# A change to a kernel

A Trainium2 kernel in Tile. Each change is traced through the code before it is run; then its result is given, and at the end why.

## The inputs

From the reference program:

~~~python
D_MODEL = 1024
BATCH = 1
SEQ = 512
DEPTH = 2
DN_HEADS = 4
DN_HEAD_DIM = 128
DN_WIDTH = DN_HEADS * DN_HEAD_DIM
DN_CONV = 4
DN_CHUNK = 64
SWA_HEADS = 8
SWA_HEAD_DIM = 64
SWA_WIDTH = SWA_HEADS * SWA_HEAD_DIM
DILATED_CONFIGS = ((128, 1), (512, 4), (2048, 16))
ATTN_BLOCK = 128
ROPE_THETA = 500000.0
ROPE_DIM = SWA_HEAD_DIM // 4
D_MIX = DN_WIDTH + SWA_WIDTH
IN_SPLITS = (3 * DN_WIDTH, DN_WIDTH, DN_HEADS, DN_HEADS, SWA_WIDTH, SWA_WIDTH, SWA_WIDTH)
IN_WIDTH = sum(IN_SPLITS)
D_FF = 2816
FFN_CONV = 3
NORM_EPS = 1e-6
kernel_name = "hymba_style_deltanet_dilated_swa_convglu"
_drawn_inputs = setup_inputs
def setup_inputs(seed: int = 0) -> dict:
    key = jax.random.key(seed)
    ks = jax.random.split(key, 16)
    f32 = jnp.float32
    def normal(k, shape, scale):
        return jax.random.normal(k, shape, f32) * scale
    def gain(k, shape):
        return 1.0 + 0.02 * jax.random.normal(k, shape, f32)
    x = normal(ks[0], (BATCH, SEQ, D_MODEL), 1.0)
    pre_mix_norm = gain(ks[1], (DEPTH, D_MODEL))
    w_in = normal(ks[2], (DEPTH, D_MODEL, IN_WIDTH), D_MODEL ** -0.5)
    dn_conv = normal(ks[3], (DEPTH, DN_CONV, 3 * DN_WIDTH), DN_CONV ** -0.5)
    dn_a_log = jnp.log(jax.random.uniform(ks[4], (DEPTH, DN_HEADS), f32, 1.0, 16.0))
    dt = jnp.exp(jax.random.uniform(ks[5], (DEPTH, DN_HEADS), f32, math.log(1e-3), math.log(1e-1)))
    dn_dt_bias = dt + jnp.log(-jnp.expm1(-dt))
    dn_out_norm = gain(ks[6], (DEPTH, DN_HEAD_DIM))
    w_out = normal(ks[7], (DEPTH, D_MIX, D_MODEL), D_MIX ** -0.5)
    post_mix_norm = gain(ks[8], (DEPTH, D_MODEL))
    pre_ffn_norm = gain(ks[9], (DEPTH, D_MODEL))
    ffn_up = normal(ks[10], (DEPTH, D_MODEL, 2 * D_FF), D_MODEL ** -0.5)
    ffn_conv = normal(ks[11], (DEPTH, FFN_CONV, 2 * D_FF), FFN_CONV ** -0.5)
    ffn_conv_bias = normal(ks[12], (DEPTH, 2 * D_FF), 0.02)
    ffn_down = normal(ks[13], (DEPTH, D_FF, D_MODEL), D_FF ** -0.5)
    post_ffn_norm = gain(ks[14], (DEPTH, D_MODEL))
    return {"x": x, "pre_mix_norm": pre_mix_norm, "w_in": w_in, "dn_conv": dn_conv,
            "dn_a_log": dn_a_log, "dn_dt_bias": dn_dt_bias, "dn_out_norm": dn_out_norm,
            "w_out": w_out, "post_mix_norm": post_mix_norm, "pre_ffn_norm": pre_ffn_norm,
            "ffn_up": ffn_up, "ffn_conv": ffn_conv, "ffn_conv_bias": ffn_conv_bias,
            "ffn_down": ffn_down, "post_ffn_norm": post_ffn_norm}
def setup_inputs(seed=0):
    import zlib
    import numpy as np
    out = dict(_drawn_inputs(seed))
    spreads = {}
    factors = {'post_ffn_norm': 3.162}
    for name, (base, spread) in spreads.items():
        noise = np.random.default_rng([zlib.crc32(name.encode()), seed]).standard_normal(out[name].shape)
        drawn = base * np.exp(spread * noise) if base else spread * noise
        out[name] = __import__('jax').numpy.asarray(drawn.astype(out[name].dtype))
    for name, factor in factors.items():
        out[name] = (out[name] * factor).astype(out[name].dtype)
    return out
~~~

## The kernel

This version passes the check below. Parts that the changes do not touch are left out, as marked.

~~~python
import math
from contextlib import ExitStack
import numpy as np
import concourse.bass as bass
import concourse.tile as tile
from concourse import mybir
from concourse._compat import with_exitstack
F32 = mybir.dt.float32
F32R = mybir.dt.float32r
AF = mybir.ActivationFunctionType
ALU = mybir.AluOpType
AX = mybir.AxisListType
PSUM = bass.MemoryType.PSUM
DRAM = bass.MemoryType.DRAM
P = 128
S = 512
D = 1024
KD = D // P
DEPTH = 2
NH = 4
NC = S // P
AH = 8
DH = 64
DFF = 2816
KF = DFF // P
EPS = 1e-6
HALVES = ((0, 256), (256, 512))
FULL = ((0, 512),)
CM = ("k", "v", "q", "z")
TM = ("bq", "bk", "bv")
ORDER = ("k", "v", "bq", "bk", "bv", "q", "z")
C_ID, C_U, C_M, C_COS, C_SIN, C_ONE, C_BD, C_EV, C_OD = 0, 128, 256, 512, 576, 640, 641, 655, 658
C_W = 664
V_PM, V_QM, V_PF, V_QF, V_DC, V_FC, V_FB = 0, 8, 16, 24, 32, 80, 212
V_NX, V_ON = 256, 264
V_W = 265
LOG = []
class _Sched:
    def __init__(self):
        self.t = 0.0
        self.free = {"dve": 0.0, "act": 0.0, "pool": 0.0}
        self.jobs = []
        self.n = 0
        self.slots = {}
        self.flags = {}
    def spawn(self, gen, prio=1, at=0.0):
        self.jobs.append([prio, self.n, max(self.t, at), gen])
        self.n += 1
        self.jobs.sort(key=lambda j: (j[0], j[1]))
# ... lines 50 to 62 left out
    def op(self, eng, cost, after=0.0):
        start = max(self.free[eng], self.t, after)
        self.free[eng] = start + cost
        LOG.append((eng, self.t, start, start + cost))
        return start + cost + 0.1
    def idle(self, engs, most):
        end = self.t + most
        while True:
            eng = min(engs, key=lambda e: self.free[e])
            if self.free[eng] <= self.t or self.t >= end:
                return eng
            yield min(self.free[eng], end)
    def get(self, key, n):
        s = self.slots.setdefault(key, [0.0] * n)
        while not s:
            yield self.t + 0.2
        at = min(s)
        s.remove(at)
        if at > self.t:
            yield at
    def put(self, key, at):
        self.slots[key].append(at)
    def set(self, flag, at=None):
        self.flags[flag] = self.t if at is None else at
    def wait(self, *flags):
        for f in flags:
            while f not in self.flags:
                yield self.t + 0.2
            if self.flags[f] > self.t:
                yield self.flags[f]
@with_exitstack
def kernel_body(ctx: ExitStack, tc: tile.TileContext, xT, w_ab, w_cm, w_tm, w_o, w_up, w_dn,
# ... lines 95 to 97 left out
    cp = ctx.enter_context(tc.tile_pool(name="cp", bufs=1))
    wp = ctx.enter_context(tc.tile_pool(name="wp", bufs=4))
    hp = ctx.enter_context(tc.tile_pool(name="hp", bufs=1))
    sp = ctx.enter_context(tc.tile_pool(name="sp", bufs=1))
    xp = ctx.enter_context(tc.tile_pool(name="xp", bufs=1))
    kp = ctx.enter_context(tc.tile_pool(name="kp", bufs=1))
    pg = ctx.enter_context(tc.tile_pool(name="pg", bufs=4, space=PSUM))
    dp = ctx.enter_context(tc.tile_pool(name="dp", bufs=1, space=DRAM))
    ctx.enter_context(tc.manual_schedule())
    sc = _Sched()
    def mm(ps, lhsT, rhs, start, stop):
        n = rhs.free_size()
        if rhs.dtype == F32R:
            sc.t += n / 2400.0 if n >= 256 else 0.107
        else:
            sc.t += max(0.214 if lhsT.free_size() > 64 else 0.11, n / 600.0)
        pe.matmul(ps, lhsT, rhs, start=start, stop=stop)
        import sys as _s; _f=_s._getframe(1); _f=_f.f_back if _f.f_code.co_name in ("mm3",) else _f; LOG.append(("pe", sc.t, sc.t, sc.t, _f.f_code.co_name+":"+str(_f.f_lineno), n, str(rhs.dtype)))
    def transposes(dst, srcs):
        for i, s in enumerate(srcs):
            sc.t += 0.109
            pe.transpose(dst[:, i * P:(i + 1) * P], s, ident)
    def act(out_, in_, func, after=0.0, **kw):
        ptr = sum(1 for k in ("scale", "bias") if k in kw and not isinstance(kw[k], float))
        nc.scalar.activation(out_, in_, func, **kw)
        return sc.op("act", 0.1 + out_.free_size() * 8.3e-4 + 0.09 * ptr, after)
    def tt(out_, a, b, op, after=0.0, eng="dve"):
        (nc.vector if eng == "dve" else nc.gpsimd).tensor_tensor(out_, a, b, op=op)
        n = out_.free_size()
        return sc.op(eng, 0.07 + n * 1.05e-3 if eng == "dve" else 0.18 + n * 2.07e-3, after)
    def ts(out_, a, s1, s2, op0, op1=None, after=0.0, eng="dve"):
        e = nc.vector if eng == "dve" else nc.gpsimd
        if op1 is None:
            e.tensor_scalar(out_, a, s1, None, op0=op0)
        else:
            e.tensor_scalar(out_, a, s1, s2, op0=op0, op1=op1)
        n = out_.free_size()
        return sc.op(eng, 0.07 + n * 1.0e-3 if eng == "dve" else 0.17 + n * 8.5e-4, after)
    def stt(out_, a, s, b, op0, op1, after=0.0):
        nc.vector.scalar_tensor_tensor(out_, a, s, b, op0=op0, op1=op1)
        return sc.op("dve", 0.07 + out_.free_size() * 1.05e-3, after)
    def red(out_, a, after=0.0):
        nc.vector.tensor_reduce(out_, a, axis=AX.X, op=ALU.add)
        return sc.op("dve", 0.07 + a.free_size() * 1.05e-3, after)
    def vcopy(out_, a, after=0.0):
        nc.vector.tensor_copy(out_, a)
        return sc.op("dve", 0.07 + out_.free_size() * 1.0e-3, after)
    def recip(out_, a, after=0.0):
        nc.vector.reciprocal(out_, a)
        return sc.op("dve", 0.07 + out_.free_size() * 6.4e-3, after)
    BUFS = {"A": 2, "B": 2, "C": 2, "sq": 2, "acc": 1, "acc2": 1, "vh": 1, "rs": 1}
    PB = {"g": 4, "s": 3, "o": 1}
    def work(tag, cols=512, dt=F32):
        return kp.tile([P, cols], dt, tag=tag, bufs=BUFS[tag], name=tag)
    def wget(tag, cols=512):
        yield from sc.get(tag, BUFS[tag])
        return work(tag, cols)
    def psum(tag):
        return pg.tile([P, 512], F32, tag=tag, bufs=PB[tag], name="ps" + tag)
    def pget(tag):
        yield from sc.get("ps" + tag, PB[tag])
        return psum(tag)
    def pput(tag, at):
        sc.put("ps" + tag, at)
    def v4(ap):
        return ap.rearrange("p (a b) -> p a b", a=4)
    def bc(ap, n=P):
        return ap.unsqueeze(2).to_broadcast(list(ap.shape) + [n])
    cc = cp.tile([P, C_W], F32, name="cc")
    ident = cc[:, C_ID:C_ID + P]
    utri = cc[:, C_U:C_U + P]
    one = cc[:, C_ONE:C_ONE + 1]
    mhalf = cp.tile([P, 16], F32, name="mhalf")
    nc.gpsimd.memset(mhalf, -0.5)
    table = [None]
    def tables(name):
        if table[0] != name:
            table[0] = name
            nc.scalar.preload_act_table_set(name)
            sc.op("act", 1.28)
    T_EXP, T_SILU, T_GELU = "exp_and_others", "silu_and_others", "gelu_apprx_tanh_and_others"
# ... lines 179 to 189 left out
    RAW, HL = 2, 4
    wraw, wunit = {}, {}
    wst = {"take": 0}
    def load(u, at):
        src, cols = wseq[u]
        raw = wp.tile([P, 1024], F32, tag="raw", bufs=RAW, name="raw")
        sync.dma_start(raw[:, :cols], src)
        wraw[u] = raw
        sc.set(("raw", u), at)
    def loader():
        sc.slots["raw"] = []
        for u in range(RAW, len(wseq)):
            yield from sc.get("raw", RAW)
            load(u, sc.t + 3.2)
            if u == RAW:
                sync.dma_start(cc, cst)
    def splitter():
        for u, (src, cols) in enumerate(wseq):
# ... lines 208 to 210 left out
            hi = wp.tile([P, 1024], F32R, tag="hi", bufs=HL, name="whi")
            lo = wp.tile([P, 1024], F32R, tag="lo", bufs=HL, name="wlo")
# ... lines 213 to 217 left out
            else:
                eng = "dve" if sc.free["dve"] < max(sc.free["pool"], sc.t) + 1.1 else "pool"
            r = tt(lo[:, :cols], raw[:, :cols], hi[:, :cols].bitcast(F32), ALU.subtract, eng=eng)
            wunit[u] = (hi, lo)
            sc.put("raw", r)
            sc.set(("wu", u), r)
    def take():
        u = wst["take"]
        wst["take"] += 1
        yield from sc.wait(("wu", u))
        return wunit.pop(u)
    def free(n=1):
        for _ in range(n):
            sc.put("wu", sc.t)
    def mm3(ps, wh, wl, xh, xl, first, last):
        mm(ps, wh, xh, first, False)
        mm(ps, wh, xl, False, False)
        mm(ps, wl, xh, False, last)
    def mmk(ps, unit, k, x, seg, first, last):
        hi, lo = unit
        t0, t1 = seg
        xh, xl = x
        mm3(ps[:, t0:t1], hi[:, k * P:(k + 1) * P], lo[:, k * P:(k + 1) * P], xh[:, t0:t1], xl[:, t0:t1],
            first, last)
    xt = [xp.tile([P, 2, S], F32, tag=f"x{j}", name=f"xt{j}") for j in range(4)]
    def xs(m):
        return xt[m // 2][:, m % 2]
    def load_vec(l):
        v = cp.tile([P, V_W], F32, tag="vv", bufs=1, name="vv")
        r = cp.tile([P, 8], F32, tag="rc", bufs=1, name="rc")
        sync.dma_start(v, vec[l])
        sync.dma_start(r, rowc[l])
        return v, r
    def load_ab(l):
        wa = kp.tile([P, KD, 8], F32, tag="wa", bufs=1, name="wa")
        sync.dma_start(wa, w_ab[l])
        return wa
    def split_ab(wa):
        was = kp.tile([P, KD, 16], F32R, tag="was", bufs=1, name="was")
        r = act(was[:, :, 0:8], wa, AF.Copy)
        yield r
        tt(was[:, :, 8:16], wa, was[:, :, 0:8].bitcast(F32), ALU.subtract, after=r)
        return was
    vv, rc = load_vec(0)
# ... lines 262 to 267 left out
    def row_rstd(acc, seg, dst, tok):
        t0, t1 = seg
        c0, c1 = t0 // P, t1 // P
        ps = yield from pget("o")
        for c in range(c0, c1):
            mm(ps[:, c:c + 1], acc[:, c * P:(c + 1) * P], one, True, True)
        r = ts(tok[:, c0:c1], ps[:, c0:c1], 1.0 / D, EPS, ALU.mult, ALU.add)
        yield r
# ... lines 276 to 278 left out
        for c in range(c0, c1):
            mm(ps[:, c * P:(c + 1) * P], tok[:, c:c + 1].to_broadcast([P, P]), ident, True, True)
        r = act(dst[:, t0:t1], ps[:, t0:t1], AF.Copy)
        pput("o", r)
        return r
    def new_hx():
        g = [hp.tile([P, 4, 2, S], F32R, tag=f"h{j}", name=f"hx{j}") for j in range(2)]
        HG[0] = g
        return [g[m // 4][:, m % 4] for m in range(KD)]
    def hl(tiles):
        return lambda kt: (tiles[kt][:, 0], tiles[kt][:, 1])
    def scale_split(key, m, seg, hx, gain, acc2, after):
        t0, t1 = seg
        x = xs(m)[:, t0:t1]
        hi = hx[m][:, 0, t0:t1]
        r = act(hi, x, AF.Identity, scale=gain, after=after)
        if key != "in":
            sc.spawn(square_sum(key, m, seg, acc2), 0)
        yield r
        r = stt(hx[m][:, 1, t0:t1], x, gain, hi.bitcast(F32), ALU.mult, ALU.subtract, after=r)
        sc.set(("hx", key, m, t0), r)
        if key == "in":
# ... lines 301 to 315 left out
    def reserve(n):
        u0 = wst["take"]
        wst["take"] += n
        return list(range(u0, u0 + n))
    def ready_at(flag):
        return sc.flags.get(flag, 1e9) <= sc.t
    def lead(key, pss, units, rhs, seg, last, extra=None):
        n = len(units)
        left = [(i, kt) for i in range(n) for kt in range(KD)]
        if extra is not None:
            left = left[:KD] + [(n, kt) for kt in range(KD)] + left[KD:]
        while left:
# ... lines 328 to 337 left out
            else:
                mmk(pss[i], wunit[units[i]], kt, rhs(kt), seg, len(mine) == KD, len(mine) == 1)
                if last and len(mine) == 1:
                    wunit.pop(units[i])
                    free()
            yield
    def out_rows(key, nt, rhs, nk, post, pre, dst, wait_rhs=None, flags=None):
# ... lines 345 to 362 left out
        def done(m, ps):
            if m < 6:
                yield from sc.get("ABC"[m % 3], 2)
                hw[m] = work("ABC"[m % 3])
            else:
                hw[m] = ps
            sc.spawn(evac(m, ps), 0)
# ... lines 370 to 388 left out
            for m0 in range(3):
                yield from done(m0, pss[m0])
            m0 = 3
        for m in range(m0, full):
            ps = yield from pget("g")
            for kt in range(nk):
                if wait_rhs is not None and m == 0:
                    yield from wait_rhs(kt)
                if kt % 8 == 0:
                    u = yield from take()
                mmk(ps, u, kt % 8, rhs(kt), FULL[0], kt == 0, kt == nk - 1)
                if kt % 8 == 7 or kt == nk - 1:
                    free()
                yield
            yield from done(m, ps)
        us = []
        for _ in range(nt * ((nk + 7) // 8)):
            u = yield from take()
            us.append(u)
        yield from sc.get("rs", 1)
        rs = work("rs")
        hx = acc2 = None
        if pre is not None:
            yield from sc.get("acc2", 1)
            acc2 = work("acc2")
            hx = new_hx()
        left = {"m": 16}
        def row(m, seg, tail, after):
            t0, t1 = seg
            x = xs(m)[:, t0:t1]
            r = rs[:, t0:t1]
            if m < 6:
                h = hw[m][:, t0:t1]
                d = tt(h, h, r, ALU.mult, after=after)
            else:
                h = yield from wget("vh")
                h = h[:, t0:t1]
                src = tail[m] if m in tail else hw[m]
                d = stt(h, src[:, t0:t1], vv[:, post + m:post + m + 1], r, ALU.mult, ALU.mult, after=after)
            yield d
            d = tt(x, x, h, ALU.add, after=d, eng="pool" if m in (2, 5) else "dve")
            if m >= 6:
                sc.put("vh", d)
            if m in tail or (m == 6 and t0):
                pput("g", d)
            if m < 6 and t0:
                sc.put("ABC"[m % 3], d)
            yield d
            if pre is None:
                sync.dma_start(dst[:, m, t0:t1], x)
            else:
                yield from scale_split(key, m, seg, hx, vv[:, pre + m:pre + m + 1], acc2, d)
            left["m"] -= 1
        def tail_sum(m, ps, seg):
            t0, t1 = seg
            yield sc.t + 0.1
            sq = yield from wget("vh")
            r = act(sq[:, t0:t1], ps[:, t0:t1], AF.Square)
            yield r
            yield from sc.wait(*[(key, "sum", j) for j in range(full)])
            r = tt(acc[:, t0:t1], acc[:, t0:t1], sq[:, t0:t1], ALU.add, after=r)
            sc.put("vh", r)
            sc.set((key, "tail", m, t0), r)
        def chain(seg, tail):
            t0, t1 = seg
            yield from sc.wait(*[(key, "tail", m, t0) for m in tail])
            yield sc.t + 0.1
            r = yield from row_rstd(acc, seg, rs, kp.tile([P, 4], F32, tag="rtp", bufs=2, name="rtp"))
            yield r
            for m in range(KD):
                sc.spawn(row(m, seg, tail, r), 0, at=r + 0.6 * m)
            if t0:
                sc.put("acc", r)
                while left["m"]:
                    yield sc.t + 0.2
                sc.set((key, "out"))
        nu = (nk + 7) // 8
        for seg in HALVES:
            tail = {}
            for i, m in enumerate(range(full, 8)):
                ps = yield from pget("g")
                tail[m] = ps
                for kt in range(nk):
                    mmk(ps, us[i * nu + kt // 8], kt % 8, rhs(kt), seg, kt == 0, kt == nk - 1)
                    if seg[0] and (kt % 8 == 7 or kt == nk - 1):
                        free()
                    yield
                sc.spawn(tail_sum(m, ps, seg), 0)
            sc.spawn(chain(seg, tail), 0)
        return hx, acc2, rs
    def pre_rstd(key, acc2, seg, rs, rt):
        yield from sc.wait(*[("sq", key, m, seg[0]) for m in range(KD)])
        r = yield from row_rstd(acc2, seg, rs, rt)
        sc.set(("rs", key, seg[0]), r)
        if seg[1] == S:
            sc.put("acc2", r)
    def conv_first(y, u, taps, bias, after):
        kw = {} if bias is None else {"bias": bias}
        return act(y, u, AF.Identity, scale=taps[-1], after=after, **kw)
    def conv_rest(y, u, taps, after):
        r = after
        for j in range(len(taps) - 1):
            s = len(taps) - 1 - j
            r = stt(y[:, s:], u[:, :S - s], taps[j], y[:, s:], ALU.mult, ALU.add, after=r)
        return r
    def tok_sumsq(src, dst):
        sq = yield from wget("sq")
        r = act(sq, src, AF.Square)
        yield r
        r = red(dst, v4(sq), after=r)
        sc.put("sq", r)
        return r
    def next_ab(l):
        wa = load_ab(l)
        yield sc.t + 4.0
        wab[l] = yield from split_ab(wa)
    wab = {}
    def mixer(l, key, hx, acc2, rs, segs):
        rhs = hl(hx)
        was = wab[l]
        pab = yield from pget("g")
        pss = []
        for _ in range(3):
            p_ = yield from pget("s")
            pss.append(p_)
        us = reserve(3)
        def ab_rows(kt, seg, first, last):
            t0, t1 = seg
            for j in range(2):
                mm(pab[0:16, t0:t1], was[:, kt], rhs(kt)[j][:, t0:t1], first and j == 0, last and j == 1)
        rt = kp.tile([P, 4], F32, tag="rt", bufs=1, name="rt")
        for seg in segs:
            yield from lead(key, pss, us, rhs, seg, seg is segs[-1], ab_rows)
            sc.spawn(pre_rstd(key, acc2, seg, rs, rt), 0)
        if l == 0:
            xd = xT
        else:
            yield from sc.wait(((l - 1, "f"), "out"))
            xd = dp.tile([P, KD, S], F32, name="xspill")
            for j in range(4):
                sync.dma_start(xd[:, 2 * j:2 * j + 2], xt[j])
        def small(name, cols=4):
            return kp.tile([P, 4, cols], F32, tag="dn_" + name, bufs=1, name="dn_" + name)
        qraw = sp.tile([P, 4, S], F32, tag="s0", name="qraw")
        kd = sp.tile([P, 4, 4, P], F32, tag="s1", name="kd")
        kT = sp.tile([P, 4, S], F32, tag="s2", name="kT")
        vb = sp.tile([P, 4, 4, P], F32, tag="s3", name="vb")
        e = sp.tile([P, 4, 4, P], F32, tag="s4", name="edec")
        xiT = sp.tile([P, 4, 4, P], F32, tag="s5", name="xiT")
        am = sp.tile([P, 4, 4, P], F32, tag="s6", name="am")
        xi = sp.tile([P, 4, 4, P], F32, tag="s7", name="xi")
        bT = [sp.tile([P, 4, S], F32, tag=f"s{8 + i}", name=f"bT{i}") for i in range(2)]
        bv = sp.tile([P, 4, S], F32, tag="s10", name="bv")
        beta, g, t1, t2, t3, gc, eg, kds, dc, beg, rq, dk, br2, vsc = (small(x) for x in (
            "beta", "g", "t1", "t2", "t3", "gc", "eg", "kds", "dc", "beg", "rq", "dk", "br2", "vsc"))
        ea = kp.tile([P, 4], F32, tag="dn_ea", bufs=1, name="dn_ea")
        ab = small("ab", 8)
        zt = []
        def K(*a):
            return (l,) + a
        ready = [("rs", key, s_[0]) for s_ in segs] + [("vec", l)]
        def gates():
            ps = yield from pget("o")
            abr = yield from wget("C")
            r = vcopy(abr[0:16], pab[0:16])
            pput("g", r)
            yield r
            for c in range(NC):
                sc.t += 0.1
                pe.transpose(ps[:, c * 16:(c + 1) * 16], abr[0:16, c * P:(c + 1) * P], ident[0:16, 0:16])
            pv = ps[:, 0:64].rearrange("p (c k) -> p c k", c=4)
            vcopy(ab, pv[:, :, 8:16])
            r = tt(ab, pv[:, :, 0:8], ab, ALU.add)
            pput("o", r)
            sc.put("C", r)
            yield from sc.wait(*ready)
            r = tt(ab, ab, bc(rt, 8), ALU.mult)
            b, a = ab[:, :, 0:4], ab[:, :, 4:8]
            tables(T_EXP)
            act(ea, rc[:, 0:4], AF.Exp)
            rb = act(beta, b, AF.Exp, scale=-1.0, after=r)
            tt(g, a, rc[:, 4:8].unsqueeze(1).to_broadcast([P, 4, 4]), ALU.add)
            r = stt(t1, g, -1.0, g, ALU.mult, ALU.min)
            r = act(t1, t1, AF.Exp, after=r)
            yield r
            ts(beta, beta, 1.0, None, ALU.add, after=rb)
            recip(beta, beta)
            ts(t2, t1, 2.0, None, ALU.add)
            recip(t2, t2)
            tt(t1, t1, t2, ALU.mult)
            tt(t2, t1, t1, ALU.mult)
            r = ts(t3, t2, 1.0 / 15, None, ALU.mult)
            for k in (13, 11, 9, 7, 5, 3):
                r = stt(t3, t3, 1.0 / k, t2, ALU.add, ALU.mult, after=r)
            stt(t3, t3, 1.0, t1, ALU.add, ALU.mult)
            ts(g, g, 0.0, None, ALU.max)
            stt(g, t3, 2.0, g, ALU.mult, ALU.add)
            r = stt(g, g, -1.0, ea.unsqueeze(1).to_broadcast([P, 4, 4]), ALU.mult, ALU.mult)
            yield r + 1.0
            ps = yield from pget("o")
            mm(ps[:, 0:16], utri, g.rearrange("p a b -> p (a b)"), True, True)
            r = vcopy(gc, ps[:, 0:16].rearrange("p (a b) -> p a b", a=4))
            pput("o", r)
            r = act(eg, gc, AF.Exp, after=r)
            sc.set(K("eg"), r)
        def decays():
            for c in range(NC):
                ps = yield from pget("o")
                for h in range(NH):
                    mm(ps[:, h * P:(h + 1) * P], g[:, c, h:h + 1].to_broadcast([P, P]), utri, True, True)
                pv = v4(ps)
                last = pv[:, :, P - 1]
                act(dc[:, c], last, AF.Exp)
                tt(kds[:, c], last, gc[:, c], ALU.subtract)
                r = tt(e[:, c], pv, bc(gc[:, c]), ALU.subtract)
                pput("o", r)
                act(kds[:, c], kds[:, c], AF.Exp)
                r = act(e[:, c], e[:, c], AF.Abs, after=r)
                r = act(e[:, c], e[:, c], AF.Exp, scale=-1.0, after=r)
                yield
            sc.set(K("gates"), r)
        def conv(kind, h, ps, ptag):
            yield from sc.wait(*ready)
            m = 4 * CM.index(kind) + h
            if kind == "z":
                yield from sc.wait(*[K("x", c) for c in range(NC)])
                if not zt:
                    zt.append(sp.tile([P, 4, S], F32, tag="s6", name="zt"))
                r = tt(zt[0][:, h], ps, rs, ALU.mult)
                pput(ptag, r)
            else:
                u = yield from wget("A")
                r = tt(u, ps, rs, ALU.mult)
                pput(ptag, r)
                yield r
                dst = {"k": kT, "v": vb, "q": qraw}[kind][:, h]
                y = dst.rearrange("p c t -> p (c t)") if kind == "v" else dst
                taps = [vv[:, V_DC + 4 * m + j:V_DC + 4 * m + j + 1] for j in range(4)]
                r = conv_first(y, u, taps, None, r)
                yield r
                r = conv_rest(y, u, taps, r)
                sc.put("A", r)
            sc.set(K("cv", kind, h), r)
        def silu(kind, heads=range(NH)):
            if heads[0]:
                yield from sc.wait(K("exps"))
                tables(T_SILU)
            yield from sc.wait(K("eg" if kind == "k" else "gates"), *[K("cv", kind, h) for h in heads])
            t = {"k": kT, "v": vb, "q": qraw}[kind] if kind != "z" else zt[0]
            t = t[:, heads[0]:heads[-1] + 1]
            tables(T_SILU)
            r = act(t, t, AF.Silu)
            if kind != "z":
                tables(T_EXP)
            if kind == "k":
                sc.spawn(decays(), 0)
            for h in heads:
                sc.spawn({"k": k_head, "v": v_head, "q": q_head, "z": z_head}[kind](h), 1, at=r)
        def k_head(h):
            pt = yield from pget("s")
            transposes(pt, [kT[:, h, c * P:(c + 1) * P] for c in range(NC)])
            r = yield from tok_sumsq(pt, dk[:, :, h])
            r = ts(dk[:, :, h], dk[:, :, h], EPS, None, ALU.add, after=r)
            sc.set(K("k", h), r)
            r = tt(kd[:, h], v4(pt), bc(kds[:, :, h]), ALU.mult)
            pput("s", r)
        def k_scales():
            yield from sc.wait(*[K("k", h) for h in range(NH)])
            recip(br2, dk)
            r = tt(br2, br2, beta, ALU.mult)
            sc.set(K("br2"), r)
            r = stt(beg, eg, -1.0, br2, ALU.mult, ALU.mult)
            nc.gpsimd.tensor_tensor(dk, dk, mhalf.rearrange("p (a b) -> p a b", a=4), op=ALU.pow)
            r = sc.op("pool", 2.6, r)
            yield r
            r = tt(vsc, beta, dk, ALU.mult, after=r)
            sc.set(K("vsc"), r)
        def v_head(h):
            yield from sc.wait(K("vsc"))
            pt = yield from pget("s")
            transposes(pt, [vb[:, h, c] for c in range(NC)])
            r = tt(vb[:, h], v4(pt), bc(vsc[:, :, h]), ALU.mult)
            pput("s", r)
            sc.set(K("v", h), r)
        def q_head(h):
            pt = yield from pget("s")
            transposes(pt, [qraw[:, h, c * P:(c + 1) * P] for c in range(NC)])
            r = yield from tok_sumsq(pt, rq[:, :, h])
            pput("s", r)
            r = ts(rq[:, :, h], rq[:, :, h], EPS, EPS * P, ALU.add, ALU.mult, after=r)
            sc.set(K("q", h), r)
        scr_a = dp.tile([P, 16, P], F32, tag="scr_a", name="scr_a")
        scr_x = dp.tile([P, 16, 16], F32, tag="scr_x", name="scr_x")
        scr_xt = dp.tile([P, 16, 16], F32, tag="scr_xt", name="scr_xt")
        def inverse():
            yield from sc.wait(K("gates"), K("br2"))
            for c in range(NC):
                ps = yield from pget("s")
                for h in range(NH):
                    kc = kT[:, h, c * P:(c + 1) * P]
                    mm(ps[:, h * P:(h + 1) * P], kc, kc, True, True)
                for h in range(NH):
                    r = stt(am[:, c, h], ps[:, h * P:(h + 1) * P], br2[:, c, h:h + 1], e[:, c, h],
                            ALU.mult, ALU.mult)
                pput("s", r)
                yield r
                sync.dma_start(scr_a[:, 4 * c:4 * c + 4], am[:, c])
                masked(c, 0)
            yield sc.t + 2.5
            yield from sc.get("acc", 1)
            db = kp.tile([P, 16, 16], F32, tag="acc", bufs=1, name="db")
            src = scr_a.rearrange("(b r) m f -> b m r f", b=8)
            for b in range(8):
                sync.dma_start(db[16 * b:16 * b + 16], src[b, :, :, 16 * b:16 * b + 16])
            yield from sc.get("C", 2)
            xpr = kp.tile([P, 2, 16, 16], F32, tag="C", bufs=2, name="xpr")
            x, pr = xpr[:, 0], xpr[:, 1]
            nc.gpsimd.memset(x, 0.0)
            nc.gpsimd.memset(x.rearrange("p a b -> p (a b)")[:, 0::17], 1.0)
            sc.op("pool", 0.5)
            yield sc.t + 5.5
            r = ts(db, db, -1.0, None, ALU.mult)
            for i in range(1, 16):
                r = tt(pr[:, 0:i, 0:i], db[:, i, 0:i].unsqueeze(1).to_broadcast([P, i, i]),
                       x[:, 0:i, 0:i].rearrange("p j c -> p c j"), ALU.mult, after=r)
                yield r
                r = red(x[:, i, 0:i], pr[:, 0:i, 0:i], after=r)
                yield r
            r = vcopy(pr, x.rearrange("p a b -> p b a"), after=r)
            sc.put("acc", r)
            yield r
            sync.dma_start(scr_x, x)
            sync.dma_start(scr_xt, pr)
            yield sc.t + 2.5
            sc.put("C", sc.t)
            yield from sc.get("acc", 1)
            cpt = kp.tile([P, 2, 16, 16], F32, tag="acc", bufs=1, name="cpt")
            for i, scr in enumerate((scr_xt, scr_x)):
                src = scr.rearrange("(b m) r c -> b r m c", b=8)
                for b in range(8):
                    sync.dma_start(cpt[16 * b:16 * b + 16, i], src[b])
            yield sc.t + 7.5
            sc.slots["cpt"] = []
            for c in range(NC):
                r = expand(xi[:, c], cpt[:, 1, 4 * c:4 * c + 4], 16, "pool" if c % 2 else "dve")
                sc.spawn(doubles(c, cpt[:, 0, 4 * c:4 * c + 4]), 1, at=r)
            while len(sc.slots["cpt"]) < NC:
                yield sc.t + 0.2
            sc.put("acc", sc.t)
        def masked(c, lv):
            mask = cc[:, C_M + P * lv:C_M + P * (lv + 1)]
            return tt(xiT[:, c], am[:, c], mask.unsqueeze(1).to_broadcast([P, 4, P]), ALU.mult, eng="pool")
        def expand(dst, src, s, eng="dve", after=0.0):
            nb = P // s
            b0 = C_BD + {16: 0, 32: 8, 64: 12}[s]
            return tt(dst.rearrange("p h (b k) -> p h b k", b=nb),
                      src.unsqueeze(2).to_broadcast([P, 4, nb, s]),
                      bc(cc[:, b0:b0 + nb], s).unsqueeze(1).to_broadcast([P, 4, nb, s]), ALU.mult, eng=eng,
                      after=after)
        def doubles(c, x):
            tag = "C"
            tmp = yield from wget(tag)
            for lv, s in ((0, 16), (1, 32)):
                w = tmp[:, 0:4 * s].rearrange("p (h k) -> p h k", h=4)
                y = tmp[:, 128:128 + 8 * s] if lv else tmp[:, 384:512]
                y = y.rearrange("p (h k) -> p h k", h=4)
                ev, od = (cc[:, k + lv:k + lv + 1] for k in (C_EV, C_OD))
                ps = yield from pget("s")
                for h in range(NH):
                    mm(ps[:, h * s:(h + 1) * s], xiT[:, c, h], x[:, h], True, True)
                r = vcopy(w, ps[:, 0:4 * s].rearrange("p (h k) -> p h k", h=4))
                pput("s", r)
                if lv == 0:
                    masked(c, 1)
                ts(y[:, :, 0:s], x, ev, None, ALU.mult)
                yield r
                ps = yield from pget("s")
                for h in range(NH):
                    mm(ps[:, h * s:(h + 1) * s], xi[:, c, h], w[:, h], True, True)
                r = stt(y[:, :, s:2 * s], x, od, ps[:, 0:4 * s].rearrange("p (h k) -> p h k", h=4),
                        ALU.mult, ALU.subtract)
                pput("s", r)
                if lv == 0:
                    sc.put("cpt", r)
                x = y
                r = expand(xi[:, c], x, 2 * s, after=r)
                yield r
                ps = yield from pget("s")
                transposes(ps, [xi[:, c, h] for h in range(NH)])
                r = act(xi[:, c], v4(ps), AF.Copy)
                pput("s", r)
                yield r
            lo, up = slice(0, 64), slice(64, P)
            ps = yield from pget("s")
            for h in range(NH):
                mm(ps[lo, h * 64:(h + 1) * 64], am[up, c, h, lo], x[up, h], True, True)
            w2 = yield from wget("sq")
            r = vcopy(w2[lo, 0:256], ps[lo, 0:256])
            pput("s", r)
            ts(xiT[:, c, :, lo], x, cc[:, C_EV + 2:C_EV + 3], None, ALU.mult)
            act(xiT[up, c, :, up], x[up], AF.Copy)
            yield r
            ps = yield from pget("s")
            for h in range(NH):
                mm(ps[lo, h * 64:(h + 1) * 64], xi[lo, c, h, lo], w2[lo, h * 64:(h + 1) * 64], True, True)
            sc.put("sq", sc.t)
            r = ts(xiT[lo, c, :, up], ps[lo, 0:256].rearrange("p (h k) -> p h k", h=4), -1.0, None, ALU.mult)
            pput("s", r)
            sc.put(tag, r)
            sc.set(K("x", c), r)
        def qk():
            yield from sc.wait(*[K("q", h) for h in range(NH)])
            for c in range(NC):
                r = tt(e[:, c], e[:, c], utri.unsqueeze(1).to_broadcast([P, 4, P]), ALU.mult, eng="pool")
                yield r
                ps = yield from pget("s")
                for h in range(NH):
                    mm(ps[:, h * P:(h + 1) * P], kT[:, h, c * P:(c + 1) * P],
                       qraw[:, h, c * P:(c + 1) * P], True, True)
                r = tt(e[:, c], v4(ps), e[:, c], ALU.mult, after=r)
                pput("s", r)
                sc.set(K("qk", c), r)
        xw3 = xp.tile([P, 2, S], F32, tag="x3", name="xw3")
# ... lines 812 to 814 left out
        def finish_o(c):
            ss = kp.tile([P, 4], F32, tag=f"sso{c}", bufs=1, name="sso")
            sq = yield from wget("sq")
            r = act(v4(sq), vb[:, :, c], AF.Square)
            yield r
            r = red(ss, v4(sq), after=r)
            sc.put("sq", r)
            yield r
# ... lines 823 to 827 left out
        def scan():
            yield from sc.wait(*[K("v", h) for h in range(NH)])
            for c in range(NC):
                yield from sc.wait(K("x", c))
                if c:
                    r_ = yield from wget("C")
                    ps = yield from pget("s")
                    for h in range(NH):
                        mm(ps[:, hs[h]], kT[:, h, c * P:(c + 1) * P], st[:, hs[h]], True, True)
                    for h in range(NH):
                        r = stt(r_[:, hs[h]], ps[:, hs[h]], beg[:, c, h:h + 1], vb[:, h, c],
# ... lines 839 to 842 left out
                for h in range(NH):
                    mm(ps[:, hs[h]], xiT[:, c, h], r_[:, hs[h]] if c else vb[:, h, 0], True, True)
                if c:
                    sc.put("C", sc.t)
# ... lines 847 to 849 left out
                if c:
                    yield from sc.wait(*[K("q", h) for h in range(NH)])
                    po = yield from pget("s")
                    for h in range(NH):
                        mm(po[:, hs[h]], qraw[:, h, c * P:(c + 1) * P], st[:, hs[h]], True, True)
                    r2 = tt(vb[:, :, c], v4(po), bc(eg[:, c]), ALU.mult)
                    pput("s", r2)
                yield r
                if c < NC - 1:
                    ps = yield from pget("s")
                    for h in range(NH):
                        mm(ps[:, hs[h]], kd[:, h, c], vn[:, hs[h]], True, True)
                    if c:
                        for h in range(NH):
                            r = stt(st[:, hs[h]], st[:, hs[h]], dc[:, c, h:h + 1], ps[:, hs[h]],
                                    ALU.mult, ALU.add)
                    else:
# ... lines 867 to 870 left out
                for h in range(NH):
                    mm(po[:, hs[h]], e[:, c, h], vn[:, hs[h]], True, True)
                sc.put("C", sc.t)
                if c:
                    r2 = tt(vb[:, :, c], v4(po), vb[:, :, c], ALU.add)
                else:
                    r2 = act(vb[:, :, c], v4(po), AF.Copy)
                pput("s", r2)
                sc.spawn(finish_o(c), 0, at=r2)
                yield r
        mixt = []
        def merge(c):
            yield from sc.wait(K("scan", c))
            o = vb[:, :, c]
            r = tt(o, o, bc(rq[:, c]), ALU.mult)
            yield r
            pt = yield from pget("s")
            transposes(pt, [o[:, h] for h in range(NH)])
            r = act(o, v4(pt), AF.Copy, scale=vv[:, V_ON:V_ON + 1])
            pput("s", r)
            sc.set(K("mc", c), r)
        def z_head(h):
            z = zt[0][:, h]
            yield from sc.wait(*[K("mc", c) for c in range(NC)])
            r = tt(z, z, vb[:, h].rearrange("p c t -> p (c t)"), ALU.mult)
            yield r
            yield from split_in(h, z)
        def split_in(k, src):
            yield from sc.wait(K("mix"))
            r = act(mixt[k][:, 0], src, AF.Copy)
            yield r
            r = tt(mixt[k][:, 1], src, mixt[k][:, 0].bitcast(F32), ALU.subtract, after=r)
            sc.set(K("mt", k), r)
        def free_rs():
            yield from sc.wait(*[K("cv", "z", h) for h in range(NH)])
            sc.put("rs", sc.t)
        cosr, sinr = v4(cc[:, C_COS:C_COS + 64]), v4(cc[:, C_SIN:C_SIN + 64])
        def rope(i, c, ps):
            yield from sc.wait(*ready)
            t = yield from wget("AB"[c // 2])
            r = act(t, ps, AF.Identity, scale=rt[:, c:c + 1])
            pput("g", r)
            yield r
            sq = yield from sc.get("sq", 2)
            rab = kp.tile([P, 2, AH, 16], F32, tag="sq", bufs=2, name="rab")
            ra, rb = rab[:, 0], rab[:, 1]
            tv = t.rearrange("p (h d) -> p h d", h=AH)
            def tab(tb, lo, hi):
                return tb[:, c, lo:hi].unsqueeze(1).to_broadcast([P, AH, hi - lo])
            tt(ra, tv[:, :, 0:16], tab(cosr, 0, 16), ALU.mult)
            tt(rb[:, :, 0:8], tv[:, :, 8:16], tab(sinr, 0, 8), ALU.mult)
# ... lines 922 to 927 left out
            sc.put("AB"[c // 2], sc.t)
            r = act(bT[i][:, :, c * P:(c + 1) * P], v4(pt), AF.Copy, scale=DH ** -0.5 if i == 0 else 1.0)
            pput("s", r)
            sc.set(K("b", i, c), r)
        def v_evac(c, ps):
            yield from sc.wait(*ready)
            r = act(bv[:, c], ps, AF.Identity, scale=rt[:, c:c + 1])
            pput("g", r)
            sc.set(K("bv", c), r)
        def attention():
            yield from sc.wait(*[K("b", i, c) for i in range(2) for c in range(NC)])
            yield from sc.wait(*[K("bv", c) for c in range(NC)])
            pt0 = xp.tile([P, 2, 2, 256], F32R, tag="x2", name="pt0")
            pth = [pt0[:, 0], xp.tile([P, 4, 256], F32R, tag="x0", name="pt1h")]
            ptl = [pt0[:, 1], xp.tile([P, 4, 256], F32R, tag="x1", name="pt1l")]
# ... lines 943 to 945 left out
            def vsplit(h):
                tag = ("vh", "acc2")[h % 2]
                yield from sc.get(tag, 1)
                t = kp.tile([P, 4, 2, DH], F32R, tag=tag, bufs=1, name="vh")
                v = bv[:, :, h * DH:(h + 1) * DH]
                r = act(t[:, :, h % 2], v, AF.Copy)
                yield r
                r = tt(t[:, :, 1 - h % 2], v, t[:, :, h % 2].bitcast(F32), ALU.subtract, after=r)
                vhs[h] = t
                sc.set(K("vh", h), r)
            def score(h, i, tag):
# ... lines 957 to 960 left out
                ps = yield from pget("g")
                mm(ps[:, :n], bT[0][bs, pr, i * P:(i + 1) * P], bT[1][bs, pr, :n], True, True)
                nm = kp.tile([P, 1], F32, tag="nm", bufs=4, name="nm")
                nc.vector.tensor_tensor_reduce(s_[:, :n], ps[:, :n], lm[:, S - n:], -1.0, 3.0e38,
# ... lines 965 to 968 left out
                den = kp.tile([P, 1], F32, tag="den", bufs=4, name="den")
                tables(T_EXP)
                r = act(s_[:, :n], s_[:, :n], AF.Exp, scale=-1.0, bias=nm, accum_out=den)
                if (h, i) == (AH - 1, 3):
                    sc.set(K("exps"))
# ... lines 974 to 977 left out
                if eng == "act":
                    r = act(s_[:, :n], s_[:, :n], AF.Copy, scale=den)
                else:
                    r = ts(s_[:, :n], s_[:, :n], den, None, ALU.mult, eng="pool")
# ... lines 982 to 995 left out
                yield r
                r = tt(ptl[qp][:, 0:i + 1, qs], ptv, hi.bitcast(F32), ALU.subtract, after=r)
                pput("g", r)
                sc.set(K("p", h, i), r)
            def starts():
                for h in range(AH):
                    yield from vsplit(h)
                    for i in range(4):
                        tag = "AB"[i % 2]
                        while not sc.slots[tag]:
                            yield sc.t + 0.2
                        sc.spawn(score(h, i, tag), 1)
                        yield sc.t + 0.01
            sc.spawn(starts(), 1)
            for h in range(AH):
# ... lines 1011 to 1014 left out
                for qp in range(2):
# ... lines 1016 to 1019 left out
                    for j in range(nj):
                        q0 = P if j == nj - 1 else 0
                        for k, pp in enumerate((pth[qp], ptl[qp])):
                            mm(po[:, 256 * qp + q0:256 * (qp + 1)], vhs[h][:, j].rearrange("p e d -> p (e d)"),
                               pp[:, j, q0:], j == 0 and k == 0, j == nj - 1 and k == 1)
                    sc.put(f"pt{qp}", sc.t)
# ... lines 1026 to 1047 left out
        for name in ORDER:
# ... lines 1049 to 1062 left out
            for ui in range(4):
# ... lines 1064 to 1067 left out
                for c, j in order:
# ... lines 1069 to 1071 left out
                    ws = slice(j * S, (j + 1) * S)
                    mm(pt[c], xh[:, cs], hi[:, ws], kt == 0, False)
                    mm(pt[c], xl[:, cs], hi[:, ws], False, False)
                    mm(pt[c], xh[:, cs], lo[:, ws], False, kt == KD - 1)
                    if ui == 3 and j == 1:
                        sc.spawn(v_evac(c, pt[c]) if name == "bv" else rope(TM.index(name), c, pt[c]), 0)
# ... lines 1078 to 1084 left out
    def reload(xd):
        yield from sc.wait(*[(lx[0], "mt", j) for j in range(KD)])
        for j in range(4):
            xt[j] = xp.tile([P, 2, S], F32, tag=f"x{j}", name=f"xt{j}")
            sync.dma_start(xt[j], xd[:, 2 * j:2 * j + 2])
        sc.set(("x", lx[0]), sc.t + 5.0)
    HG = [None]
    lx = [0]
    def ffn(key, hx, acc2, rs):
        rhs = hl(hx)
        hid = [None] * 11
        rt = kp.tile([P, 4], F32, tag="rt", bufs=1, name="rt")
# ... lines 1097 to 1105 left out
        def evac(m, ps, ptag):
# ... lines 1107 to 1126 left out
            else:
# ... lines 1128 to 1132 left out
                if hid[j // 2] is None:
                    hid[j // 2] = sp.tile([P, 2, 2, S], F32R, tag=f"s{j // 2}", name="hid")
                t = hid[j // 2][:, j % 2]
                r = act(t[:, 0], g, AF.Copy)
                yield r
                r = tt(t[:, 1], g, t[:, 0].bitcast(F32), ALU.subtract)
                sc.put("C", r)
                sc.set((key, "hid", j), r)
# ... lines 1141 to 1150 left out
        def wait_hid(kt):
            yield from sc.wait((key, "hid", kt))
            if kt == KF - 1:
                tables(T_EXP)
                sc.put("rs", sc.t)
        return lambda kt: (hid[kt // 2][:, kt % 2, 0], hid[kt // 2][:, kt % 2, 1]), wait_hid
    def trunk():
# ... lines 1158 to 1165 left out
        ps = yield from pget("o")
        for _ in range(5):
            mm(ps, mhalf[:, 0:1].to_broadcast([P, P]), mhalf[:, 0:1].to_broadcast([P, S]), True, True)
        pput("o", sc.t)
        for m in range(KD):
            sc.spawn(scale_split(key, m, FULL[0], hx, vv[:, V_PM + m:V_PM + m + 1], acc2, 0.0), 0,
                     at=(5.0, 7.9, 10.8, 12.3)[m // 2])
        def first_ab():
            yield 12.4
            wab[0] = yield from split_ab(wa0)
# ... lines 1176 to 1178 left out
        for l in range(DEPTH):
# ... lines 1180 to 1185 left out
            if l + 1 < DEPTH:
                sc.spawn(next_ab(l + 1), 0)
            last = l == DEPTH - 1
            hx, acc2, rs = yield from out_rows((l, "f"), 1, rhs, KF, V_QF, None if last else V_NX, out, wait_hid)
            key = (l, "f")
            if not last:
                sc.spawn(next_vec(l), 0)
    def next_vec(l):
        nonlocal vv, rc
        yield from sc.wait(((l, "f"), "out"))
        vv, rc = load_vec(l + 1)
        sc.set(("vec", l + 1), sc.t + 2.5)
# ... lines 1198 to 1228 left out
def _pack_cm(w):
    k, n = w.shape[1] // P, w.shape[2] // P
    return np.ascontiguousarray(w.reshape(DEPTH, k, P, n, P).transpose(0, 3, 2, 1, 4).reshape(DEPTH, n, P, k * P))
def _cols(v, n):
    return v.reshape(DEPTH, n, P).transpose(0, 2, 1)
# ... lines 1234 to 1242 left out
    def inter(a):
        s = a.shape[:-1]
        return np.moveaxis(a.reshape(*s, 2, KF, P), -3, -2).reshape(*s, 2 * DFF)
# ... lines 1246 to 1268 left out
def kernel(**inputs):
# ... lines 1270 to 1273 left out
    args = [nc.dram_tensor(f"in_{n}_dram", a.shape, mybir.dt.from_np(a.dtype), kind="ExternalInput").ap()
            for n, a in arrays.items()]
    args.append(nc.dram_tensor("out_0_dram", (P, KD, S), F32, kind="ExternalOutput").ap())
# ... lines 1277 to 1282 left out
~~~

## The check

Each version is built for the chip and then run in the instruction-level simulator with its race detector on. The run must end, and the outputs must be finite and agree with the reference within bounds. A version can fail by a data race, a semaphore race, a deadlock, NaN or inf, wrong values, a read of memory that it has not written, or a refusal by the build. The simulator fills memory that was never written with NaN and refuses most reads of bytes that still belong to an earlier tile. Tile gives a tile its slot at its first write; tiles of one tag take their slots in the order in which the code first writes them, while other ready work may be reordered; a deadlock over slots is found when the kernel is built.

## Change 1, to the kernel above

~~~diff
--- before.py
+++ after.py
@@ -598,13 +598,15 @@
                     mm(ps[:, h * P:(h + 1) * P], g[:, c, h:h + 1].to_broadcast([P, P]), utri, True, True)
                 pv = v4(ps)
                 last = pv[:, :, P - 1]
+                yield sc.t + 0.15
                 act(dc[:, c], last, AF.Exp)
                 tt(kds[:, c], last, gc[:, c], ALU.subtract)
                 r = tt(e[:, c], pv, bc(gc[:, c]), ALU.subtract)
                 pput("o", r)
+                yield r
                 act(kds[:, c], kds[:, c], AF.Exp)
-                r = act(e[:, c], e[:, c], AF.Abs, after=r)
-                r = act(e[:, c], e[:, c], AF.Exp, scale=-1.0, after=r)
+                act(e[:, c], e[:, c], AF.Abs)
+                r = act(e[:, c], e[:, c], AF.Exp, scale=-1.0)
                 yield
             sc.set(K("gates"), r)
         def conv(kind, h, ps, ptag):
~~~

### Trace

1. Diff, in order, all inside `decays()` (SBUF tags dn_dc, dn_kds, s4; PSUM tag "o").
 - Hunk line 1: `yield sc.t + 0.15` between the four matmuls and the first reads of `ps`.
 - Hunk line 2: `yield r` after `pput("o", r)`, before `act(kds[:, c], kds[:, c], AF.Exp)`.
 - Hunk line 3: `Abs` and the `Exp` on `e[:, c]` lose `after=r`.
 No shape, index, pool or operand changes.

2. Is the PSUM tile safe across the first yield? Tag "o" has one slot. `pput("o", r)` still follows `act(dc...)`, `tt(kds...)` and `tt(e...)`, the only readers of `pv` and `last`. Until then any other `pget("o")` spins in `while not s`. The holder resumes on time alone, so no cycle arises.

3. Does anything read `ps` after the second yield? The remaining lines are `act(kds[:, c], kds[:, c]...)` and two on `e[:, c]`, all SBUF. A new "o" tile may be written meanwhile without harm.

4. Does dropping `after=r` lose an order? `after` reaches only `sc.op`, which computes a modelled start. Real dependencies come from Tile's access tracking, so DVE's write of `e[:, c]` still precedes Abs, then Exp. ScalarE is strict FIFO in the Trainium skill's tensor-engine page, and Tile adds the semaphores.

5. Can the activation table change during a yield? `silu` calls `tables(T_SILU)`, `act`, then `tables(T_EXP)` with no yield between for k, v and q. The z call leaves Silu loaded but waits for "gates" or "exps". "gates" is set after the last trip. No harmful change is visible for "gates"; "exps" comes only after the last attention score.

6. Who reads the results? `e` is read in `inverse` after `K("gates")` and `K("br2")`, and in `qk`. `sc.set(K("gates"), r)` still stands after c=3, with `r` from the last Exp. `dc` is read in `scan`, whose `v_head` chain follows a `silu("v")` that waits for "gates". These close.

7. `kds` has another reader: `k_head` does `r = tt(kd[:, h], v4(pt), bc(kds[:, :, h]), ALU.mult)`. It covers all four c. What holds it back? It takes `pget("s")`, transposes, and yields inside `tok_sumsq`. No `sc.wait(K("gates"))` precedes it. Only emission time separates it from `decays`, spawned just before it by `silu("k")`.

8. Model times from T, the start of `silu("k")`, with idle engines: Silu table 1.28, Silu on 2048 columns 1.8, so `r` is about T+3.2; the Exp table ends near T+4.4. `k_head(0)` starts at T+3.2, transposes 0.44, then queues its Square behind the ScalarE work already emitted. One trip of decays costs ScalarE about 1.4. Its `kd` multiply is emitted near T+5.0+1.3n, with n trips fully emitted by T+3.6: 6.3 for n=1, 7.6 for n=2.

9. Before the change a trip needs 0.856 of matmul plus about 0.7 until the slot returns. All its ScalarE lines are emitted at once, so c=0 at 0.9, c=1 at 2.4, c=2 at 4.0 and c=3 near 5.5, ahead of T+7.6.

10. After the change each trip has 0.15 and about 0.7 before the kds Exp: c=0 at 1.7, c=1 at 3.4, c=2 at 5.1, c=3 at 6.8 with nothing else on PE. That still beats 7.6 narrowly. Each yield can also admit another job's matmuls, such as an `mm3` of three 512-column F32R products at 0.64, and conv work can delay DVE. Then c=1 slips past 3.6, n falls to 1, the reader moves to 6.3, and c=3 moves past 8. The `run` lines that arbitrate are left out.

11. What would an early reader see? If `tt(kds[:, 3], ...)` is not yet emitted, Tile has no writer to order against. `dn_kds` has been given its slot by c=0, but the c=3 columns are unwritten. If only the subtract is emitted, the multiply takes exponents without Exp. `scan` uses `kd` only for `c < NC - 1`, so c=3 alone would not spoil later arithmetic, but the read itself remains.

12. Weighing: PSUM, tables, `e` and `dc` hold. The exposed access is `kd` reading `kds`, whose margin shrinks from about two microseconds to below one and can go negative under PE load. The forecast is a read of unwritten `kds` columns, uncertain because `run` is unseen.

Verdict before the run: it reads memory that it has not written, or goes out of bounds (chance of passing: 43 in 100).

### Result

The version read memory that it had not written, or went out of bounds.

~~~text
RuntimeError: Attempt to read data for sbuf tensor dn_kds_304 (id: 68) accessed memory that's partially uninitialized
~~~

## Trying a fix

Steps 7 and 11 found it: the message's tensor dn_kds_304 (id: 68) is `kds`, and "partially uninitialized" fits the all-c multiply in `k_head` emitted before `decays()` has written every `kds[:, c]`. The added yields open the gap; `k_head` needs a wait for `K("gates")`.

~~~diff
--- before.py
+++ after.py
@@ -653,4 +653,5 @@
             r = ts(dk[:, :, h], dk[:, :, h], EPS, None, ALU.add, after=r)
             sc.set(K("k", h), r)
+            yield from sc.wait(K("gates"))
             r = tt(kd[:, h], v4(pt), bc(kds[:, :, h]), ALU.mult)
             pput("s", r)
~~~

`K("gates")` is set only after all four trips have emitted their `kds` writes, so Tile can order the multiply after them. Three waiting heads may hold all three "s" slots, but `decays()` takes only "o", so no cycle appears, and `K("k", h)` is still set before the wait. The remaining risk is that later emission shifts left-out code into another order that only timing protected; this looks modest. Chance of passing: 87 in 100.

The patched version passed the check.

The pass confirms that the wait for `K("gates")` cures the unwritten read; it does not show where in `run` the order flipped, and the patched version was not run on a chip. Both added yields and the dropped `after=r` stay. In the modelled clock the flag also waits for the last `Exp` on `e[:, c]`, which the multiply does not read, so the multiply is emitted later than it need be, and waiting heads keep their "s" slots.

## Why change 1 failed

Tile orders a read only after writers already emitted, so a reader in another job must be emitted after the last write: for instance by a wait on a flag set after it, or by a spawn that follows it. Before the change only the modelled clock protected the multiply: with nothing else on PE the last write came earlier, near T+5.8.

On a chip, stale bytes in group 3 alone would go unused, since `scan` reads `kd` only under `if c < NC - 1`; an earlier group missing would give wrong values.

The trace in hindsight. The deciding steps are 7 and 11. Step 8: "about 1.4" should be 1.26 (0.10 + 0.10 + 0.53 + 0.53). Step 9: the slot's "about 0.7" is 0.78 (0.07 + 0.61 + 0.1), so c=3 is emitted near 5.8, not "5.5". Step 10: "c=3 at 6.8" is about 7.15 for its Exp, with the subtract at 6.37. There c=1 lands at 3.58, but `k_head(0)` is ready at 3.18 and, with its slots free, emits its transposes and its Square with no yield between. If `run` resumes the earlier job first, n is already 1 with nothing else on PE, so step 8's count of trips by "T+3.6" and step 10's "still beats 7.6 narrowly" do not hold: no PE load is needed. In that order step 12's margin "below one" is already about -0.8 (6.35 for the multiply against 7.15 for the last Exp on `kds`). Steps 10 and 12 rested on the unseen `run`; the result settles that the order did flip. The patched version also closes step 11's missing-Exp case, since "gates" is set after the last Exp on `kds`.

To carry over. When a change adds yields to a generator in this scheduler, check that every reader in another job, of the tiles it writes, is emitted after the last write of what it reads, for instance by an `sc.wait` on a flag set after that write or by a spawn that follows it, as `finish_o(c)` is spawned; a reader held back only by modelled time can be emitted first.
